# A change to a kernel

A Trainium2 kernel in Tile. Each change is traced through the code before it is run; then its result is given, and at the end why.

## The inputs

From the reference program:

~~~python
D_MODEL = 1024
BATCH = 1
SEQ = 1024
DEPTH = 1
D_MIX = D_MODEL
CONV_CH = D_MIX // 2
CONV_GROUPS = 8
N_HEADS = 8
HEAD_DIM = 64
ATT_CH = N_HEADS * HEAD_DIM
CONV_WIDTH = 31
GRID_W = 64
MAX_KH = 8
KW = 16
EPS = 1e-6
PROJ_OUT = 3 * CONV_CH + 4 * ATT_CH
kernel_name = "hybrid_conformer_conv_natten_block"
_first_inputs = setup_inputs
_narrow_inputs = setup_inputs
_drawn_inputs = setup_inputs
def setup_inputs(seed: int = 0) -> dict:
    key = jax.random.key(seed)
    ks = jax.random.split(key, 16)
    f32 = jnp.float32
    nrm = lambda k, s: jax.random.normal(k, s, f32)
    return {
        "x": nrm(ks[0], (BATCH, SEQ, D_MODEL)),
        "ln_g": 1.0 + 0.01 * nrm(ks[1], (DEPTH, D_MODEL)),
        "w_in": nrm(ks[2], (DEPTH, D_MODEL, PROJ_OUT)) * D_MODEL ** -0.5,
        "b_in": 0.01 * nrm(ks[3], (DEPTH, PROJ_OUT)),
        "dw_w": nrm(ks[4], (DEPTH, CONV_WIDTH, CONV_CH)) * CONV_WIDTH ** -0.5,
        "dw_b": 0.01 * nrm(ks[5], (DEPTH, CONV_CH)),
        "cln_g": 1.0 + 0.01 * nrm(ks[6], (DEPTH, CONV_CH)),
        "cln_b": 0.01 * nrm(ks[7], (DEPTH, CONV_CH)),
        "pw_w": nrm(ks[8], (DEPTH, CONV_CH, CONV_CH)) * CONV_CH ** -0.5,
        "pw_b": 0.01 * nrm(ks[9], (DEPTH, CONV_CH)),
        "rpb": 0.02 * nrm(ks[10], (DEPTH, N_HEADS, 2 * MAX_KH - 1, 2 * KW - 1)),
        "gn_conv_g": 1.0 + 0.01 * nrm(ks[11], (DEPTH, CONV_CH)),
        "gn_att_g": 1.0 + 0.01 * nrm(ks[12], (DEPTH, ATT_CH)),
        "w_out": nrm(ks[13], (DEPTH, D_MIX, D_MODEL)) * D_MIX ** -0.5,
        "final_g": 1.0 + 0.01 * nrm(ks[14], (D_MODEL,)),
    }
def setup_inputs(seed=0):
    import zlib
    import numpy as np
    out = dict(_first_inputs(seed))
    spreads = {}
    factors = {'ln_g': 5.827,
     'dw_b': 29.293,
     'cln_g': 62.635,
     'cln_b': 64.0,
     'pw_b': 45.797,
     'rpb': 8.0,
     'gn_conv_g': 62.548,
     'gn_att_g': 64.0,
     'final_g': 33.043,
     'b_in': 6.355}
    for name, (base, spread) in spreads.items():
        noise = np.random.default_rng([zlib.crc32(name.encode()), seed]).standard_normal(out[name].shape)
        drawn = base * np.exp(spread * noise) if base else spread * noise
        out[name] = __import__('jax').numpy.asarray(drawn.astype(out[name].dtype))
    for name, factor in factors.items():
        out[name] = (out[name] * factor).astype(out[name].dtype)
    return out
def setup_inputs(seed=0):
    out = dict(_narrow_inputs(seed))
    wider = {'cln_g': 8.97,
     'cln_b': 9.09,
     'pw_b': 8.93,
     'gn_conv_g': 8.89,
     'gn_att_g': 9.11,
     'final_g': 6.47}
    for name, times in wider.items():
        mean = out[name].mean()
        out[name] = (mean + times * (out[name] - mean)).astype(out[name].dtype)
    return out
def setup_inputs(seed=0):
    import zlib
    import numpy as np
    out = dict(_drawn_inputs(seed))
    spreads = {}
    factors = {}
    for name, (base, spread) in spreads.items():
        noise = np.random.default_rng([zlib.crc32(name.encode()), seed]).standard_normal(out[name].shape)
        drawn = base * np.exp(spread * noise) if base else spread * noise
        out[name] = __import__('jax').numpy.asarray(drawn.astype(out[name].dtype))
    for name, factor in factors.items():
        out[name] = (out[name] * factor).astype(out[name].dtype)
    return out
~~~

## The kernel

This version passes the check below. Parts that the changes do not touch are left out, as marked.

~~~python
from contextlib import ExitStack
from functools import partial
import concourse.bass as bass
import concourse.tile as tile
from concourse import mybir
from concourse.masks import make_identity
from concourse._compat import with_exitstack
F32 = mybir.dt.float32
F32R = mybir.dt.float32r
AF = mybir.ActivationFunctionType
ALU = mybir.AluOpType
ENG = mybir.EngineType
PSUM = bass.MemoryType.PSUM
DRAM = bass.MemoryType.DRAM
P = 128
D = 1024
T = 1024
NK = D // P
NT = T // P
C = 512
NC4 = C // P
GW = 64
ROWS = 16
KW = 16
KH = 8
TAPS = 31
EPS = 1e-6
NEG = -1e30
CH_A, CH_B, CH_ZC, CH_Q, CH_K, CH_V, CH_ZA = 0, 4, 8, 12, 16, 20, 24
V_LN, V_BIN, V_DWB, V_CLG, V_CLB, V_GNC, V_GNA, V_N = 0, 8, 36, 40, 44, 48, 52, 56
BLK = [(0, 3, 0), (1, 4, 1), (3, 4, 1), (5, 3, 2)]
BW = [24, 32, 24]
HF = [(0, 11), (4, 12)]
LEAD = "g0 g1 g2 q0 k0".split()
FILL = "g3 q1 k1 q2 k2 q3 a0 k3 a1 a2 c0 c1 c2".split()
N_PW = 16
XB = 2
B1, B4 = "tr", "ln"
KS = 4
PQ = 0.2
KHY = (0, 1)
BV = "pj"
PEL, PEA, PEB, MMO = 0.3, 0.15, 0.15, 0.0025
W_AHEAD = 12
TQ = 0.1
TURN = 0.02
QI = 0.1
LW = 10.9
SQ_DVE = (4,6)
def mk(t, offset, dims):
    return bass.AP(tensor=t.tensor, offset=t.offset + offset, ap=dims)
def size(ap):
    n = 1
    for d in ap.shape[1:]:
        n *= d
    return n
class Ring:
    def __init__(self, clock, n, slack=0.0):
        self.clock, self.free, self.slack = clock, [0.0] * n, slack
    def get(self):
        while not self.free:
            yield self.clock.now + 0.2
        t = min(self.free)
        self.free.remove(t)
        t += self.slack
        if t > self.clock.now:
            yield t
    def put(self, t=None):
        self.free.append(self.clock.now if t is None else t)
class Clock:
    HOP = 0.15
    def __init__(self, nc):
        self.nc, self.now, self.streams, self.q = nc, 0.0, [], {"act": 0.0, "dve": 0.0, "pool": 0.0}
        self.taps = iter(())
        self.jobs = []
    def spawn(self, gen, rank=0):
        i = sum(s[0] <= rank for s in self.streams)
        self.streams.insert(i, [rank, self.now, gen])
    def queue(self, e, cost, after):
        t = max(self.q[e], (self.now if after is None else after) + self.HOP) + cost
        self.q[e] = t
        return t
    def weave(self, done):
        while not done():
            while self.q["dve"] <= self.now + TQ and next(self.taps, None):
                pass
            while self.jobs and self.q["pool"] <= self.now + PQ and self.jobs[0][0] <= self.now + PQ:
                self.jobs.pop(0)[1]()
            s = next((s for s in self.streams if s[1] <= self.now + TURN), None)
            if s is None:
                self.now = min(s[1] for s in self.streams)
                continue
            try:
                t = next(s[2])
                s[1] = self.now if t is None else t
            except StopIteration:
                self.streams.remove(s)
    def mm(self, out, lhsT, rhs, start, stop):
        self.nc.tensor.matmul(out, lhsT=lhsT, rhs=rhs, start=start, stop=stop)
        self.now += max(64, size(out)) / 2400 + MMO
    def tp(self, out, in_, identity):
        self.nc.tensor.transpose(out=out, in_=in_, identity=identity)
        self.now += 0.108
    def act(self, after=None, /, **k):
        ptr = sum(not isinstance(k.get(a, 0.0), float) for a in ("scale", "bias")) + ("accum_out" in k)
        self.nc.scalar.activation(**k)
        return self.queue("act", 0.07 + 0.00084 * size(k["out"]) + 0.09 * ptr, after)
    def dve(self, fn, after=None, rate=1.0, /, **k):
        getattr(self.nc.vector, fn)(**k)
        return self.queue("dve", 0.065 + 0.00106 * rate * size(k.get("out", k.get("in_"))), after)
    def gps(self, fn, cost, after=None, /, **k):
        getattr(self.nc.gpsimd, fn)(**k)
        return self.queue("pool", cost, after)
@with_exitstack
def block(ctx: ExitStack, tc: tile.TileContext, x, vecs, w_in, dw_w, pw_w, pw_b, rpb, w_out, final_g, out):
    nc = tc.nc
    pool = lambda name, bufs, **k: ctx.enter_context(tc.tile_pool(name=name, bufs=bufs, **k))
    const = pool("const", 1)
    hnp = pool("hn", 16)
    wrp = pool("wr", 1)
    whp = pool("wh", 2)
    wlp = pool("wl", 2)
    yp = pool("y", 1)
    big = pool("big", 16)
    att = pool("att", 1)
    sm = pool("small", 4)
    ps = pool("ps", 2, space=PSUM)
    dr = pool("dr", 1, space=DRAM)
    ck = Clock(nc)
    ring = lambda n: Ring(ck, n)
    r_u, r_raw, r_w, r_x, r_uh, r_ul, r_gz, r_y = ring(16), ring(1), ring(2), ring(XB), ring(1), ring(0), ring(1), ring(1)
    r_pt, r_os = ring(2), ring(2)
    bring = lambda n: Ring(ck, n, PEB)
    r_pj, r_s, r_tr, r_o, r_ln = bring(2), bring(2), bring(2), bring(1), bring(1)
    RB, NB = {"pj": r_pj, "s": r_s, "tr": r_tr, "o": r_o, "ln": r_ln}, {"pj": 2, "s": 2, "tr": 2, "o": 1, "ln": 1}
    r_hn, r_hy = ring(0), ring(0)
    def U(name, dt=F32, shape=(P, 1024)):
        return big.tile(list(shape), dt, tag="u", name=name)
    def half_tile(tag, name, dt=F32, bufs=1):
        return att.tile([P, 512], dt, tag=tag, bufs=bufs, name=name)
    X = lambda name: half_tile("x", name, bufs=XB)
    def bank(tag, name, bufs=2):
        return ps.tile([P, 512], F32, tag=tag, bufs=bufs, name=name)
    in_order = tc.manual_schedule(engines={ENG.PE, ENG.Activation, ENG.DVE, ENG.Pool, ENG.SP})
    in_order.__enter__()
    mhalf = const.tile([P, 8], F32, name="mhalf")
    nc.gpsimd.memset(mhalf, -0.5)
    x2 = x[0]
    out2 = out[0]
    warm = const.tile([P, 1], F32, name="warm")
    nc.vector.memset(warm, 0.0)
    nc.scalar.activation(out=warm, in_=warm, func=AF.Tanh)
    ident = const.tile([P, P], F32, name="ident")
    make_identity(nc, ident)
    acc = yp.tile([P, NC4, T], F32, name="acc")
    xt = [U(f"x{t}") for t in range(NT)]
    def xload(t):
        nc.sync.dma_start(out=xt[t], in_=x2[t * P:(t + 1) * P, :])
    of = {"g": (CH_B, CH_A), "q": (CH_Q,), "k": (CH_K, CH_V), "a": (CH_ZA,), "c": (CH_ZC,), "p": ()}
    order = [c + int(f[1:]) for f in LEAD + FILL for c in of[f[0]]] + [CH_ZC + 3, CH_ZA + 3]
    def wraw(n):
        c = order[n]
        raw = wrp.tile([P, NK, P], F32, tag="wr", name=f"wr{c}")
        nc.sync.dma_start(out=raw, in_=w_in[0][:, c * P:(c + 1) * P].rearrange("(k p) n -> p k n", p=P))
        return raw
    def wtiles(n):
        c = order[n]
        return (whp.tile([P, NK, P], F32R, tag="wh", name=f"wh{c}"),
                wlp.tile([P, NK, P], F32R, tag="wl", name=f"wl{c}"))
    for t in range(4):
        xload(t)
    raw0 = wraw(0)
    for t in range(4, NT):
        xload(t)
    land = [4.5, 5.9, 7.4, 8.9, 11.8, 13.3, 14.7, 16.2]
    land_w = LW
    vec = half_tile("uh", "vec")[:V_N, :P]
    nc.scalar.dma_start(out=vec, in_=vecs)
    dwr = half_tile("ul", "dwr")[:TAPS, :C]
    nc.sync.dma_start(out=dwr, in_=dw_w[0])
    pwb = const.tile([P, C], F32, name="pwb")
    nc.sync.dma_start(out=pwb, in_=pw_b[0].partition_broadcast(P))
    cols = const.tile([P, V_N], F32, name="cols")
    pv = bank("tr", "pv")
    nc.tensor.transpose(out=pv[:, :V_N], in_=vec, identity=ident[:V_N, :V_N])
    nc.vector.tensor_copy(out=cols, in_=pv[:, :V_N])
    col = lambda r: cols[:, r:r + 1]
    hcols = const.tile([P, V_N], F32, name="hcols")
    nc.vector.tensor_scalar(out=hcols, in0=cols, scalar1=0.5, scalar2=None, op0=ALU.mult)
    hcol = lambda r: hcols[:, r:r + 1]
    dwc = const.tile([P, NC4, 32], F32, name="dwc")
    def tap_cols():
        yield 19.0
        yield from r_tr.get()
        pd = bank("tr", "pd")
        for c in range(NC4):
            ck.tp(pd[:, c * 32:c * 32 + TAPS], dwr[:, c * P:(c + 1) * P], ident[:TAPS, :TAPS])
        t = ck.dve("tensor_scalar", out=dwc[:, :, :TAPS],
                   in0=pd[:, :NC4 * 32].rearrange("p (c k) -> p c k", k=32)[:, :, :TAPS], scalar1=0.5, scalar2=None,
                   op0=ALU.mult)
        r_tr.put(t)
        r_ul.put(t)
    hi = [hnp.tile([P, T], F32R, tag="hn", name=f"hi{k}") for k in range(NK)]
    lo = [hnp.tile([P, T], F32R, tag="hn", name=f"lo{k}") for k in range(NK)]
    x_ready, hn_ready = {}, {}
    def x_tile(t):
        yield land[t]
        ss = sm.tile([P, 1], F32, tag="ss", name=f"ss{t}")
        rs = sm.tile([P, 1], F32, tag="rs", name=f"rs{t}")
        eng = "dve" if t in SQ_DVE else "act"
        while t >= 4 and ck.q[eng] > ck.now + QI:
            yield ck.now + 0.1
        if t in SQ_DVE:
            e = ck.dve("scalar_tensor_tensor", out=acc[:, t % 4, :], in0=xt[t], scalar=1.0 / 1024.0, in1=xt[t],
                       op0=ALU.mult, op1=ALU.mult, accum_out=ss)
        else:
            e = ck.act(out=acc[:, t % 4, :], in_=xt[t], func=AF.Square, scale=1.0 / 32.0, accum_out=ss)
        yield e
        ck.gps("tensor_scalar", 0.2, e, out=rs, in0=ss, scalar1=EPS, scalar2=None, op0=ALU.add)
        e = ck.gps("tensor_tensor", 0.47, 0.0, out=rs, in0=rs, in1=mhalf[:, :1], op=ALU.pow)
        yield e
        x_ready[t] = ck.dve("tensor_scalar", e, 0.55, out=xt[t], in0=xt[t], scalar1=rs, scalar2=None, op0=ALU.mult)
    def turned(h):
        todo_ = list(range(NK))
        for group in ((("tr", "tr", "s", "s", "o", "ln"),) if h == 0 else ()) + (("tr",), ("s",)) * NK:
            ks, todo_ = todo_[:len(group)], todo_[len(group):]
            pts = []
            for k, tag in zip(ks, group):
                yield from RB[tag].get()
                pts.append((k, tag, bank(tag, f"px{h}_{k}", NB[tag])))
            for j in range(4):
                t = 4 * h + j
                while t not in x_ready:
                    yield ck.now + 0.1
                if x_ready[t] + ck.HOP > ck.now:
                    yield x_ready[t] + ck.HOP
                for k, tag, pt in pts:
                    ck.tp(pt[:, j * P:(j + 1) * P], xt[t][:, k * P:(k + 1) * P], ident)
                    if j == 3:
                        sl = slice(512 * h, 512 * h + 512)
                        e = ck.act(out=hi[k][:, sl], in_=pt, func=AF.Copy, scale=col(V_LN + k))
                        ck.spawn(low(h, k, pt, sl, e, RB[tag]), -1)
            yield
        for _ in range(4):
            r_u.put()
    def all_turned():
        for h in range(2):
            yield from turned(h)
    def low(h, k, pt, sl, t, r):
        yield t
        t = ck.dve("scalar_tensor_tensor", t, out=lo[k][:, sl], in0=pt, scalar=col(V_LN + k),
                   in1=hi[k][:, sl].bitcast(F32), op0=ALU.mult, op1=ALU.subtract)
        r.put(t)
        hn_ready[k, h] = t
    bias = []
    for t in range(3):
        bias.append([const.tile([P, HF[h][1], BW[t]], F32, name=f"bias{t}_{h}") for h in range(2)])
    prob = [[const.tile([P, 4, ROWS, 8], F32, name=f"prob{h}_{a}") for a in range(2)] for h in range(2)]
    for b in sum(bias, []):
        nc.gpsimd.memset(b, NEG)
    for b in sum(prob, []):
        nc.gpsimd.memset(b, 0.0)
    ck.q["pool"] = 5.0
    ready = {}
    def split(raw, whi, wlo, after=None, eng="pool"):
        t = ck.act(after, out=whi, in_=raw, func=AF.Copy)
        k = dict(out=wlo, in0=raw, in1=whi.bitcast(F32), op=ALU.subtract)
        return ck.gps("tensor_tensor", 0.1 + 0.0022 * size(raw), t, **k) if eng == "pool" else ck.dve("tensor_tensor", t, **k)
    def prefetch():
        for n in range(len(order)):
            if n < W_AHEAD or "pw" in state:
                yield from r_raw.get()
                raw, end = (wraw(n), ck.now + 4.0) if n else (raw0, land_w)
                yield from r_w.get()
            else:
                yield from r_w.get()
                yield from r_raw.get()
                raw, end = wraw(n), ck.now + 4.0
            whi, wlo = wtiles(n)
            yield end
            for k0 in range(0, NK, KS):
                kk = slice(k0, k0 + KS)
                t = ck.act(out=whi[:, kk, :], in_=raw[:, kk, :], func=AF.Copy)
                ck.jobs.append((t, partial(low_weight, n, raw, whi, wlo, kk)))
                yield
    def low_weight(n, raw, whi, wlo, kk):
        k = dict(out=wlo[:, kk, :], in0=raw[:, kk, :], in1=whi[:, kk, :].bitcast(F32), op=ALU.subtract)
        t = ck.gps("tensor_tensor", 0.1 + 0.0022 * KS * P, **k)
        ready.setdefault(n, (whi, wlo, []))[2].extend([t] * KS)
        if kk.stop == NK:
            r_raw.put(t)
    def weight(c):
        n = order.index(c)
        while n not in ready:
            yield ck.now + 0.2
        return ready[n]
    def proj(w, h, name, order=None, tag="pj"):
        whi, wlo, wt = w
        sl = slice(512 * h, 512 * h + 512)
        def tok(a):
            return a[:, sl] if order is None else a[:, sl].rearrange(
                "p (r b c) -> p b r c", c=order, b=GW // order)
        yield from RB[tag].get()
        pj = bank(tag, name, NB[tag])
        for k in range(NK):
            while (k, h) not in hn_ready or k >= len(wt):
                yield ck.now + 0.1
            if max(hn_ready[k, h], wt[k]) > ck.now:
                yield max(hn_ready[k, h], wt[k])
            ck.mm(pj, whi[:, k, :], tok(hi[k]), k == 0, False)
            ck.mm(pj, whi[:, k, :], tok(lo[k]), False, False)
            ck.mm(pj, wlo[:, k, :], tok(hi[k]), False, k == NK - 1)
            if k < NK - 1:
                yield
        return pj, sl
    CLS = ((0, 0, 8, False), (4, 0, 11, True), (8, 4, 12, True), (12, 8, 8, False))
    rows = []
    state = {"bias": False}
    def bias_rows():
        yield from r_uh.get()
        rp = half_tile("uh", "rp")[:120, :31]
        nc.sync.dma_start(out=rp, in_=rpb[0].rearrange("h a b -> (h a) b"))
        yield from r_gz.get()
        neg = half_tile("gz", "neg")
        ck.gps("memset", 0.3, ap=neg, constant=NEG)
        yield 19.0
        e = ck.gps("tensor_scalar", 0.2, out=rp, in0=rp, scalar1=8.0, scalar2=None, op0=ALU.mult)
        yield e
        rp8 = dr.tile([8, 15, 31], F32, name="rp8")
        nc.sync.dma_start(out=rp8.rearrange("h a b -> (h a) b"), in_=rp)
        ab = []
        for t in range(3):
            w = BW[t]
            a = dr.tile([8, 16, 15, w], F32, name=f"ab{t}")
            nc.sync.dma_start(out=a.rearrange("h c r w -> (h c) (r w)"), in_=neg[:, :15 * w])
            ab.append(a)
            yield ck.now + 1.0
        yield ck.now + 2.5
        r_uh.put()
        r_gz.put()
        for t, c0, n in ((0, 8, 8), (1, 0, 16), (2, 0, 9)):
            w = BW[t]
            for h in range(8):
                dst = mk(ab[t], ((h * 16 + c0) * 15) * w, [[15 * w + 1, n], [w, 15], [1, 16]])
                src = mk(rp8, h * 15 * 31 + 7, [[0, n], [31, 15], [1, 16]])
                nc.sync.dma_start(out=dst, in_=src)
                yield ck.now + 0.3
        for t, start, cs in ((0, 0, range(8)), (2, 8, range(9, 16))):
            for c in cs:
                nc.sync.dma_start(out=ab[t][:, c, :, start:start + 16], in_=rp8[:, :, 15 - c:31 - c])
                yield ck.now + 0.3
        for t in range(3):
            w = BW[t]
            yield from r_y.get()
            a0 = att.tile([P, 2, 512], F32, tag="ytok", bufs=1, name=f"abn{t}")
            full, part = (a0[:, e, :16 * w].rearrange("p (r c) -> p r c", c=w) for e in range(2))
            nc.sync.dma_start(out=full[:, 1:16, :], in_=ab[t].rearrange("h c r w -> (h c) r w"))
            ck.gps("memset", 0.5, ap=part, constant=NEG)
            yield ck.now + 3.0
            ck.gps("tensor_copy", 0.6, out=part[:, 4:12, :], in_=full[:, 4:12, :])
            rows.append([])
            for r0, k0, n, mid in CLS:
                f = dr.tile([4, 8, 16, n * w], F32, name=f"row{t}_{r0}")
                for r in range(4):
                    o = k0 - (r0 + r) + KH
                    src = (part if mid else full)[:, o:o + n, :]
                    nc.sync.dma_start(out=f[r].rearrange("h c e -> (h c) e"),
                                      in_=src.rearrange("p r c -> p (r c)"))
                    yield ck.now + 0.3
                rows[t].append(f)
            yield ck.now + 2.5
            r_y.put()
        for t in range(3):
            yield from load_bias(0, t)
            state["bias"] = True
    def load_bias(head, t):
        for (r0, k0, n, _), f in zip(CLS, rows[t]):
            hf, rq = divmod(r0, 8)
            k0 -= HF[hf][0]
            nc.sync.dma_start(out=bias[t][hf][16 * rq:16 * rq + 64, k0:k0 + n, :].rearrange("p r c -> p (r c)"),
                              in_=f[:, head])
            yield ck.now + 0.7
    u, conv_end = [], [0.0] * 8
    def taps(j, lo_, hi_):
        t = ck.dve("tensor_scalar", None, 0.5, out=acc[:, j, lo_:hi_], in0=u[j][:, lo_:hi_],
                   scalar1=dwc[:, j, 15:16], scalar2=col(V_DWB + j), op0=ALU.mult, op1=ALU.add)
# ... lines 387 to 398 left out
        if hi_ == T:
            r_u.put(t)
    todo = []
    def all_taps():
        n = 0
        while True:
            live = todo[:2]
            if len(live) > 1 and live[0][0] == NC4 - 1:
                live = live[:1]
            if not live:
                yield False
                continue
            n += 1
            one = live[n % len(live)]
            if next(one[1], None) is None:
                todo.remove(one)
            else:
                yield True
    def glu(j):
        yield from r_u.get()
        uj = U(f"glu{j}")
        sgs, ws = {}, {}
        for e, h in ((0, 0), (1, 0), (0, 1), (1, 1)) if j == 0 else ((0, 0), (0, 1), (1, 0), (1, 1)):
            c = (CH_B, CH_A)[e] + j
            ws[e] = yield from weight(c)
            pj, sl = yield from proj(ws[e], h, f"p{'ba'[e]}{j}_{h}")
            if e == 0:
                yield from r_x.get()
                sgs[h] = X(f"sg{j}_{h}")
                t = ck.act(out=sgs[h], in_=pj, func=AF.Tanh, scale=0.5, bias=hcol(V_BIN + c))
                r_pj.put(t)
            else:
                t = ck.act(out=uj[:, sl], in_=pj, func=AF.Identity, bias=col(V_BIN + c))
                r_pj.put(t)
                ck.spawn(glu_out(j, h, uj, sgs[h], t), -1)
            if h:
                r_w.put()
            yield
    def glu_out(j, h, uj, sg, t):
        yield t
        sl = slice(512 * h, 512 * h + 512)
        t = ck.dve("scalar_tensor_tensor", t, out=uj[:, sl], in0=sg, scalar=1.0, in1=uj[:, sl], op0=ALU.add,
                   op1=ALU.mult)
        r_x.put(t)
        if h:
            u.append(uj)
            for part in ((0, T),) if j < NC4 - 1 else ((0, 512), (512, T)):
                todo.append((j, taps(j, *part)))
    pair = {}
    A, B = slice(0, 64), slice(64, 128)
    def query(i):
        for _ in range(2):
            yield from r_u.get()
        q = [U(f"q{i}_{a}", F32R) for a in range(2)]
        pair[i] = [q, None, None, None, [[], []]]
        wq = yield from weight(CH_Q + i)
        bq = col(V_BIN + CH_Q + i)
        for h in range(2):
            pq, sl = yield from proj(wq, h, f"pq{i}_{h}", 16)
            ck.spawn(q_out(i, q, pq, sl, bq), -1)
            if h:
                r_w.put()
            yield
    def kv(i):
        bk, bv = col(V_BIN + CH_K + i), col(V_BIN + CH_V + i)
        for _ in range(4):
            yield from r_u.get()
# ... lines 466 to 487 left out
    def copy(out, in_):
        nc.sync.dma_start(out=out.bitcast(F32), in_=in_.bitcast(F32))
# ... lines 490 to 524 left out
    def v_out(i, vt, t):
        for _ in range(2):
# ... lines 527 to 530 left out
        for g4 in range(2):
            yield from RB[BV].get()
            pt = ps.tile([P, 4, 2, 64], F32, tag=BV, bufs=NB[BV], name=f"pvt{i}_{g4}")
# ... lines 534 to 543 left out
        pair[i][3] = v, t
    def group_scale(src, ms, sq, sums=None):
        g = sq.rearrange("p (g d) -> p g d", d=64)
        t = ck.act(out=g, in_=src, func=AF.Square, scale=0.125)
# ... lines 548 to 558 left out
    def grid(ap):
        return ap.rearrange("p (r c) -> p r c", c=GW)
    blocks = [(i, a, b) for i in range(4) for a in range(2) for b in range(4)]
    sumss, p_ready, ya, at = {}, {}, {}, [-1]
    def scores(n):
        i, a, b = blocks[n]
        while i not in pair or len(pair[i][4][a]) < 4 or not state["bias"]:
            yield ck.now + 0.2
        q, kh, kl, _, _ = pair[i]
# ... lines 568 to 571 left out
        ks = slice(8 * g0, 8 * g0 + w)
# ... lines 573 to 585 left out
    def softmax(n, sps):
# ... lines 587 to 589 left out
        if b == 0:
            sumss[head] = sm.tile([P, 8], F32, tag="sums", bufs=2, name=f"sums{head}")
        mins = []
        for hf in range(2):
            mx = sm.tile([P, 1], F32, tag="mx", name=f"mx{head}_{b}_{hf}")
# ... lines 595 to 608 left out
    def attention():
        yield from scores(0)
        for n, (i, a, b) in enumerate(blocks):
# ... lines 612 to 619 left out
            if b == 0 and a == 0:
                yield from r_y.get()
                ytok = att.tile([P, 8, 2, 64], F32, tag="ytok", bufs=1, name=f"ytok{i}")
# ... lines 623 to 658 left out
            os_ = att.tile([P, 256], F32, tag="os", bufs=2, name=f"os{head}_{b}")
# ... lines 660 to 673 left out
    def head_out(i, a, ytok, po):
        ms = sm.tile([P, 8], F32, tag="ms", name=f"ams{2 * i + a}")
# ... lines 676 to 700 left out
    def pw_load():
        while at[0] < N_PW:
            yield ck.now + 0.5
        for a in range(2):
# ... lines 705 to 709 left out
            raw = wrp.tile([P, 2, C], F32, tag="wr", name=f"pwr{a}")
# ... lines 711 to 720 left out
    def pointwise(t):
# ... lines 722 to 732 left out
        st = sm.tile([P, 6], F32, tag="st", name=f"st{t}")
        mv = sm.tile([P, 2], F32, tag="mv", name=f"mv{t}")
# ... lines 735 to 741 left out
        rs = sm.tile([P, 1], F32, tag="rs", name=f"lrs{t}")
# ... lines 743 to 757 left out
        th = half_tile("ul", f"th{t}")
# ... lines 759 to 762 left out
        uh, ul = half_tile("uh", f"uh{t}", F32R), half_tile("ul", f"ul{t}", F32R)
# ... lines 764 to 782 left out
        ms = sm.tile([P, 8], F32, tag="ms", name=f"cms{t}")
        y3 = y.rearrange("p (g d) -> p g d", d=64)
        e = yield from group_scale(y3, ms, half_tile("ul", f"csq{t}"))
# ... lines 786 to 797 left out
    def y_ready(c, h):
        if c < CH_Q:
            while any(t not in ln_end for t in range(4 * h, 4 * h + 4)):
                yield ck.now + 0.3
            yield max(ln_end[t] for t in range(4 * h, 4 * h + 4))
            return acc[:, c % 4, :]
        while c - CH_ZA not in ya:
            yield ck.now + 0.3
        y, t = ya[c - CH_ZA]
        yield t
        return y
    def gated(y, pz, c, h, banks):
        yield from r_gz.get()
        th = half_tile("gz", f"gz{c}_{h}")
        t1 = ck.act(out=th, in_=pz, func=AF.Tanh, scale=0.5, bias=hcol(V_BIN + c))
        yield t1
        t = ck.dve("scalar_tensor_tensor", t1, out=y, in0=pz, scalar=col(V_BIN + c), in1=y, op0=ALU.add, op1=ALU.mult)
        banks.put(t)
        t = ck.dve("scalar_tensor_tensor", t, out=y, in0=th, scalar=1.0, in1=y, op0=ALU.add, op1=ALU.mult)
        r_gz.put(t)
        return t
    def gate(c, h):
        wz = yield from weight(c)
        tag = "s" if c == CH_ZC + 2 else "pj"
        pz, sl = yield from proj(wz, h, f"pz{c}_{h}", None, tag)
        if h:
            r_w.put()
        ck.spawn(gate_out(pz, sl, c, h, RB[tag]), -1)
        yield
    def gate_out(pz, sl, c, h, banks):
        y = yield from y_ready(c, h)
        yield from gated(y[:, sl], pz, c, h, banks)
    def work(items):
        does = {"g": glu, "q": query, "k": kv}
        n = 0
        while n < len(items):
            f, i = items[n][0], int(items[n][1:])
            n += 1
            if f == "p":
                while "pw_slots" not in state:
                    yield ck.now + 0.2
            elif f in does:
                yield from does[f](i)
            elif f == "a" or items[n:n + 1] != [f"c{i + 1}"]:
                for h in range(2):
                    yield from gate((CH_ZA if f == "a" else CH_ZC) + i, h)
# ... lines 844 to 848 left out
    def fill():
        yield from work(FILL)
        state["fill"] = True
    def lead():
        yield from work(LEAD)
        ck.spawn(attention(), 1)
        ck.spawn(fill(), 5)
        state["lead"] = True
    del r_u.free[8:]
    ck.taps = all_taps()
    for t in range(NT):
        ck.spawn(x_tile(t), -2 if t < 4 else 1)
    ck.spawn(all_turned(), 0)
    ck.spawn(tap_cols(), -1)
    ck.spawn(prefetch(), -1)
    ck.spawn(bias_rows(), 2)
    ck.spawn(lead(), 5)
    ck.weave(lambda: "lead" in state)
    ck.spawn(pw_load(), 0)
    ck.weave(lambda: "fill" in state and 3 in ya)
    woh, wol, xr, ysp = {}, {}, {}, {}
    K_BIG, r_five, r_xr = 2, ring(5), ring(2)
    raws = []
    def out_raws():
        for k in K_OUT:
            yield from r_five.get()
            yield from r_u.get()
            raws.append((U(f"wor{k}"), max(ck.now, raws[-1][1] - 2.5 if raws else 0) + 4.0))
            nc.sync.dma_start(out=raws[-1][0], in_=w_out[0][k * P:(k + 1) * P, :])
            yield
    def out_weights():
        for n, k in enumerate(K_OUT):
            while len(raws) <= n:
                yield ck.now + 0.2
            raw, land = raws[n]
            r = r_u if n < K_BIG else r_hn
            for _ in range(2):
                yield from r.get()
            if n < K_BIG:
                hi_, lo_ = U(f"woh{k}", F32R), U(f"wol{k}", F32R)
            else:
                hi_, lo_ = (hnp.tile([P, D], F32R, tag="hn", name=f"wo{s}{k}") for s in "hl")
# ... lines 891 to 896 left out
    LATE = (3, 7)
    K_OUT = [k for k in range(NK) if k not in LATE] + list(LATE)
# ... lines 899 to 906 left out
        ws = []
# ... lines 908 to 927 left out
    def split_y(t):
        tsl = slice(t * P, (t + 1) * P)
        if t % 4 < 2:
            yield from r_hy.get()
            yield from r_hy.get()
            yh, yl = (hnp.tile([P, NK, P], F32R, tag="hn", name=f"y{s}{t}") for s in "hl")
# ... lines 934 to 941 left out
    def parts(t, es):
        yh, yl = yts[t]
        for e, src in es:
            a = ck.act(out=yh[:, e, :], in_=src, func=AF.Copy)
            yield a
            a = ck.dve("tensor_tensor", a, out=yl[:, e, :], in0=src, in1=yh[:, e, :].bitcast(F32), op=ALU.subtract)
            for k in range(3) if e == slice(0, 3) else (e,):
                ysp[t, k] = yh, yl, a
    def split_late(t):
        tsl = slice(t * P, (t + 1) * P)
        for e, src in ((3, acc[:, 3, tsl]), (7, ya[3][0][:, tsl])):
            while (e, t // 4) not in last or t not in yts:
                yield ck.now + 0.2
            yield last[e, t // 4]
            yield from parts(t, [(e, src)])
    yts = {}
    def out_tiles():
        for t in range(NT):
            yield from split_y(t)
    def out_late():
        for t in range(NT):
            yield from split_late(t)
    def x_again():
        for t in range(NT):
            yield from r_xr.get()
            yield from r_u.get()
            xr[t] = U(f"xr{t}")
            nc.sync.dma_start(out=xr[t], in_=x2[t * P:(t + 1) * P, :])
    def out_mm(po, t, k, sl):
        while (t, k) not in ysp or k not in woh:
            yield ck.now + 0.1
        yh, yl, a = ysp[t, k]
        yield max(a, woh[k][1])
        ck.mm(po, yh[:, k, :], woh[k][0][:, sl], k == K_OUT[0], False)
        ck.mm(po, yh[:, k, :], wol[k][:, sl], False, False)
        ck.mm(po, yl[:, k, :], woh[k][0][:, sl], False, k == K_OUT[-1])
    def pieces(t):
        ends = (0, 512, 768, 1024) if t == NT - 1 else (0, 512, 1024)
        return [slice(a, b) for a, b in zip(ends, ends[1:])]
    def finish(t, n, sl, po, ss):
        while t not in xr:
# ... lines 983 to 986 left out
        junk = half_tile(("uh", "ul")[n % 2], f"oj{t}_{n}")[:, :size(po)]
# ... lines 988 to 996 left out
        rs = sm.tile([P, 1], F32, tag="rs", name=f"ors{t}")
# ... lines 998 to 1010 left out
    def out_proj():
        tags = ("tr", "tr", "s", "s", "o", "ln", "pj", "pj")
        i = 0
        for ts in ((0, 1), (2,), (3,), (4,), (5,), (6,), (7,)):
            po, ss = {}, {}
            for t in ts:
                ss[t] = sm.tile([P, 3], F32, tag="st", name=f"oss{t}")
# ... lines 1018 to 1031 left out
            else:
                t = ts[0]
                for n, sl in enumerate(pieces(t)):
                    for k in K_OUT:
                        yield from out_mm(po[t, n][0], t, k, sl)
                    ck.spawn(finish(t, n, sl, po[t, n][0], ss[t]), -1)
                    RB[po[t, n][1]].put(ck.now + 1.0)
                    yield
            for t in ts:
                for _ in range(2):
                    (r_hy if t % 4 < 2 else r_u).put()
    fgs = []
    def final_rows():
        yield from r_u.get()
        fgs.append(U("fg"))
        nc.sync.dma_start(out=fgs[0], in_=final_g.partition_broadcast(P))
    state["out"] = -1
    ck.spawn(out_raws(), -1)
    ck.spawn(out_weights(), -1)
    ck.spawn(final_rows(), -1)
    ck.spawn(final_gates(), 5)
    ck.weave(lambda: bool(fgs))
    fg = fgs[0]
    ck.spawn(out_tiles(), 0)
    ck.spawn(out_late(), 0)
    ck.spawn(x_again(), 0)
    ck.spawn(out_proj(), 6)
    ck.weave(lambda: state["out"] == NT - 1 and len(ck.streams) == 0)
    in_order.__exit__(None, None, None)
_VECS = ["ln_g", "b_in", "dw_b", "cln_g", "cln_b", "gn_conv_g", "gn_att_g"]
_INS = ["x", "vecs", "w_in", "dw_w", "pw_w", "pw_b", "rpb", "w_out", "final_g"]
def kernel(**inputs):
    import numpy as np
    import concourse.bacc as bacc
    from concourse.bass_utils import run_bass_kernel_spmd
    nc = bacc.Bacc("TRN2", target_bir_lowering=False, num_devices=1)
    inputs = dict(inputs, vecs=np.concatenate([np.asarray(inputs[n])[0].reshape(-1, P) for n in _VECS]))
    arrays, args = {}, []
    for name in _INS:
        a = np.ascontiguousarray(inputs[name])
        arrays[f"in_{name}"] = a
        args.append(nc.dram_tensor(f"in_{name}", a.shape, mybir.dt.from_np(a.dtype), kind="ExternalInput").ap())
    o = nc.dram_tensor("out_0", (1, T, D), F32, kind="ExternalOutput").ap()
    with tile.TileContext(nc) as tc:
        block(tc, *args, o)
    r = run_bass_kernel_spmd(nc, [arrays], core_ids=[0])
    return r.results[0]["out_0"]
~~~

## The check

Each version is built for the chip and then run in the instruction-level simulator with its race detector on. The run must end, and the outputs must be finite and agree with the reference within bounds. A version can fail by a data race, a semaphore race, a deadlock, NaN or inf, wrong values, a read of memory that it has not written, or a refusal by the build. The simulator fills memory that was never written with NaN and refuses most reads of bytes that still belong to an earlier tile. Tile gives a tile its slot at its first write; tiles of one tag take their slots in the order in which the code first writes them, while other ready work may be reordered; a deadlock over slots is found when the kernel is built.

## Change 1, to the kernel above

~~~diff
--- before.py
+++ after.py
@@ -44,9 +44,7 @@
 W_AHEAD = 12
 TQ = 0.1
 TURN = 0.02
-QI = 0.1
-LW = 10.9
-SQ_DVE = (4,6)
+RAW = ((0, 0), (1, 0), (0, 1))
 def mk(t, offset, dims):
     return bass.AP(tensor=t.tensor, offset=t.offset + offset, ap=dims)
 def size(ap):
@@ -112,7 +110,7 @@
         getattr(self.nc.gpsimd, fn)(**k)
         return self.queue("pool", cost, after)
 @with_exitstack
-def block(ctx: ExitStack, tc: tile.TileContext, x, vecs, w_in, dw_w, pw_w, pw_b, rpb, w_out, final_g, out):
+def block(ctx: ExitStack, tc: tile.TileContext, x, xt, vecs, w_in, taps_w, pw_w, pw_b, rpb, w_out, final_g, out):
     nc = tc.nc
     pool = lambda name, bufs, **k: ctx.enter_context(tc.tile_pool(name=name, bufs=bufs, **k))
     const = pool("const", 1)
@@ -128,7 +126,7 @@
     dr = pool("dr", 1, space=DRAM)
     ck = Clock(nc)
     ring = lambda n: Ring(ck, n)
-    r_u, r_raw, r_w, r_x, r_uh, r_ul, r_gz, r_y = ring(16), ring(1), ring(2), ring(XB), ring(1), ring(0), ring(1), ring(1)
+    r_u, r_raw, r_w, r_x, r_uh, r_ul, r_gz, r_y = ring(16), ring(1), ring(2), ring(XB), ring(1), ring(1), ring(1), ring(1)
     r_pt, r_os = ring(2), ring(2)
     bring = lambda n: Ring(ck, n, PEB)
     r_pj, r_s, r_tr, r_o, r_ln = bring(2), bring(2), bring(2), bring(1), bring(1)
@@ -153,105 +151,104 @@
     ident = const.tile([P, P], F32, name="ident")
     make_identity(nc, ident)
     acc = yp.tile([P, NC4, T], F32, name="acc")
-    xt = [U(f"x{t}") for t in range(NT)]
-    def xload(t):
-        nc.sync.dma_start(out=xt[t], in_=x2[t * P:(t + 1) * P, :])
+    xc = [U(f"xc{k}") for k in range(NK)]
+    def xload(k0, n, h):
+        for k in range(k0, k0 + n):
+            nc.sync.dma_start(out=xc[k][:, 512 * h:512 * h + 512], in_=xt[k][:, 512 * h:512 * h + 512])
+    def tload(t):
+        nc.sync.dma_start(out=acc[:, t % 4, :], in_=x2[t * P:(t + 1) * P, :])
     of = {"g": (CH_B, CH_A), "q": (CH_Q,), "k": (CH_K, CH_V), "a": (CH_ZA,), "c": (CH_ZC,), "p": ()}
     order = [c + int(f[1:]) for f in LEAD + FILL for c in of[f[0]]] + [CH_ZC + 3, CH_ZA + 3]
     def wraw(n):
         c = order[n]
         raw = wrp.tile([P, NK, P], F32, tag="wr", name=f"wr{c}")
-        nc.sync.dma_start(out=raw, in_=w_in[0][:, c * P:(c + 1) * P].rearrange("(k p) n -> p k n", p=P))
+        nc.sync.dma_start(out=raw, in_=w_in[c])
         return raw
     def wtiles(n):
         c = order[n]
         return (whp.tile([P, NK, P], F32R, tag="wh", name=f"wh{c}"),
                 wlp.tile([P, NK, P], F32R, tag="wl", name=f"wl{c}"))
+    cols = const.tile([P, V_N], F32, name="cols")
+    nc.scalar.dma_start(out=cols, in_=vecs)
+    dwc = const.tile([P, NC4, 32], F32, name="dwc")
+    nc.scalar.dma_start(out=dwc, in_=taps_w)
+    raws0 = [wrp.tile([P, NK, P], F32, tag="wr", name=f"wr{order[0]}"), U(f"wr{order[1]}", F32, (P, NK, P))]
+    land, at_ = {}, 0.0
+    def first(key, size, fn, *a):
+        nonlocal at_
+        fn(*a)
+        at_ += size
+        land[key] = 3.0 + 2.9 * at_
+    def wload(n, k0, m):
+        nc.sync.dma_start(out=raws0[n][:, k0:k0 + m, :], in_=w_in[order[n]][:, k0:k0 + m, :])
+    for h in range(2):
+        for k in range(NK):
+            first(("x", k, h), 0.25, xload, k, 1, h)
+            if h == 0 and k in (0, 3):
+                first(("w", 0, (k + 1) // 4), 0.25, wload, 0, 4 * (k // 3), 4)
+        if h == 0:
+            first(("w", 1, 0), 0.5, wload, 1, 0, NK)
     for t in range(4):
-        xload(t)
-    raw0 = wraw(0)
-    for t in range(4, NT):
-        xload(t)
-    land = [4.5, 5.9, 7.4, 8.9, 11.8, 13.3, 14.7, 16.2]
-    land_w = LW
-    vec = half_tile("uh", "vec")[:V_N, :P]
-    nc.scalar.dma_start(out=vec, in_=vecs)
-    dwr = half_tile("ul", "dwr")[:TAPS, :C]
-    nc.sync.dma_start(out=dwr, in_=dw_w[0])
+        first(("t", t), 0.5, tload, t)
     pwb = const.tile([P, C], F32, name="pwb")
     nc.sync.dma_start(out=pwb, in_=pw_b[0].partition_broadcast(P))
-    cols = const.tile([P, V_N], F32, name="cols")
-    pv = bank("tr", "pv")
-    nc.tensor.transpose(out=pv[:, :V_N], in_=vec, identity=ident[:V_N, :V_N])
-    nc.vector.tensor_copy(out=cols, in_=pv[:, :V_N])
     col = lambda r: cols[:, r:r + 1]
     hcols = const.tile([P, V_N], F32, name="hcols")
     nc.vector.tensor_scalar(out=hcols, in0=cols, scalar1=0.5, scalar2=None, op0=ALU.mult)
     hcol = lambda r: hcols[:, r:r + 1]
-    dwc = const.tile([P, NC4, 32], F32, name="dwc")
-    def tap_cols():
-        yield 19.0
-        yield from r_tr.get()
-        pd = bank("tr", "pd")
-        for c in range(NC4):
-            ck.tp(pd[:, c * 32:c * 32 + TAPS], dwr[:, c * P:(c + 1) * P], ident[:TAPS, :TAPS])
-        t = ck.dve("tensor_scalar", out=dwc[:, :, :TAPS],
-                   in0=pd[:, :NC4 * 32].rearrange("p (c k) -> p c k", k=32)[:, :, :TAPS], scalar1=0.5, scalar2=None,
-                   op0=ALU.mult)
-        r_tr.put(t)
-        r_ul.put(t)
+    nc.vector.tensor_scalar(out=dwc, in0=dwc, scalar1=0.5, scalar2=None, op0=ALU.mult)
     hi = [hnp.tile([P, T], F32R, tag="hn", name=f"hi{k}") for k in range(NK)]
     lo = [hnp.tile([P, T], F32R, tag="hn", name=f"lo{k}") for k in range(NK)]
-    x_ready, hn_ready = {}, {}
-    def x_tile(t):
-        yield land[t]
-        ss = sm.tile([P, 1], F32, tag="ss", name=f"ss{t}")
-        rs = sm.tile([P, 1], F32, tag="rs", name=f"rs{t}")
-        eng = "dve" if t in SQ_DVE else "act"
-        while t >= 4 and ck.q[eng] > ck.now + QI:
-            yield ck.now + 0.1
-        if t in SQ_DVE:
-            e = ck.dve("scalar_tensor_tensor", out=acc[:, t % 4, :], in0=xt[t], scalar=1.0 / 1024.0, in1=xt[t],
-                       op0=ALU.mult, op1=ALU.mult, accum_out=ss)
-        else:
-            e = ck.act(out=acc[:, t % 4, :], in_=xt[t], func=AF.Square, scale=1.0 / 32.0, accum_out=ss)
-        yield e
-        ck.gps("tensor_scalar", 0.2, e, out=rs, in0=ss, scalar1=EPS, scalar2=None, op0=ALU.add)
-        e = ck.gps("tensor_tensor", 0.47, 0.0, out=rs, in0=rs, in1=mhalf[:, :1], op=ALU.pow)
-        yield e
-        x_ready[t] = ck.dve("tensor_scalar", e, 0.55, out=xt[t], in0=xt[t], scalar1=rs, scalar2=None, op0=ALU.mult)
-    def turned(h):
-        todo_ = list(range(NK))
-        for group in ((("tr", "tr", "s", "s", "o", "ln"),) if h == 0 else ()) + (("tr",), ("s",)) * NK:
-            ks, todo_ = todo_[:len(group)], todo_[len(group):]
-            pts = []
-            for k, tag in zip(ks, group):
-                yield from RB[tag].get()
-                pts.append((k, tag, bank(tag, f"px{h}_{k}", NB[tag])))
+    raw_ready, hn_ready, rs_ready, raw_done = {}, {}, {}, {}
+    rsb = U("rsb")
+    def x_raw(k, h):
+        yield land["x", k, h]
+        sl = slice(512 * h, 512 * h + 512)
+        t = ck.act(out=hi[k][:, sl], in_=xc[k][:, sl], func=AF.Copy, scale=col(V_LN + k))
+        yield t
+        raw_ready[k, h] = ck.dve("scalar_tensor_tensor", t, out=lo[k][:, sl], in0=xc[k][:, sl], scalar=col(V_LN + k),
+                                 in1=hi[k][:, sl].bitcast(F32), op0=ALU.mult, op1=ALU.subtract)
+    def stats():
+        for h in range(2):
+            tag = ("o", "ln")[h]
+            yield from RB[tag].get()
+            pb = bank(tag, f"rsb{h}", NB[tag])
             for j in range(4):
                 t = 4 * h + j
-                while t not in x_ready:
-                    yield ck.now + 0.1
-                if x_ready[t] + ck.HOP > ck.now:
-                    yield x_ready[t] + ck.HOP
-                for k, tag, pt in pts:
-                    ck.tp(pt[:, j * P:(j + 1) * P], xt[t][:, k * P:(k + 1) * P], ident)
-                    if j == 3:
-                        sl = slice(512 * h, 512 * h + 512)
-                        e = ck.act(out=hi[k][:, sl], in_=pt, func=AF.Copy, scale=col(V_LN + k))
-                        ck.spawn(low(h, k, pt, sl, e, RB[tag]), -1)
+                yield land["t", t]
+                ss = sm.tile([P, 1], F32, tag="ss", name=f"ss{t}")
+                rs = sm.tile([P, 1], F32, tag="rs", name=f"rs{t}")
+                e = ck.act(out=acc[:, j, :], in_=acc[:, j, :], func=AF.Square, scale=1.0 / 32.0, accum_out=ss)
+                if h == 0:
+                    tload(t + 4)
+                    land["t", t + 4] = max(land.get(("t", t + 3), 0.0), e + 3.0) + 1.5
+                yield e
+                ck.gps("tensor_scalar", 0.25, e, out=rs, in0=ss, scalar1=EPS, scalar2=None, op0=ALU.add)
+                e = ck.gps("tensor_tensor", 0.57, 0.0, out=rs, in0=rs, in1=mhalf[:, :1], op=ALU.pow)
+                yield e + PEA
+                ck.tp(pb[:, j * P:(j + 1) * P], rs.broadcast_to([P, P]), ident)
+            e = ck.act(out=rsb[:, 512 * h:512 * h + 512], in_=pb, func=AF.Copy)
+            RB[tag].put(e)
+            rs_ready[h] = e
+    def normalise(h):
+        while h not in raw_done or h not in rs_ready:
+            yield ck.now + 0.1
+        yield rs_ready[h]
+        sl = slice(512 * h, 512 * h + 512)
+        for k in range(NK):
+            t = ck.dve("scalar_tensor_tensor", out=xc[k][:, sl], in0=xc[k][:, sl], scalar=col(V_LN + k), in1=rsb[:, sl],
+                       op0=ALU.mult, op1=ALU.mult)
+            ck.spawn(split_x(k, h, sl, t), -1)
             yield
-        for _ in range(4):
-            r_u.put()
-    def all_turned():
-        for h in range(2):
-            yield from turned(h)
-    def low(h, k, pt, sl, t, r):
-        yield t
-        t = ck.dve("scalar_tensor_tensor", t, out=lo[k][:, sl], in0=pt, scalar=col(V_LN + k),
-                   in1=hi[k][:, sl].bitcast(F32), op0=ALU.mult, op1=ALU.subtract)
-        r.put(t)
+    def split_x(k, h, sl, t):
+        yield t
+        t = ck.act(t, out=hi[k][:, sl], in_=xc[k][:, sl], func=AF.Copy)
+        yield t
+        q = dict(out=lo[k][:, sl], in0=xc[k][:, sl], in1=hi[k][:, sl].bitcast(F32), op=ALU.subtract)
+        t = ck.gps("tensor_tensor", 1.4, t, **q) if k % 2 else ck.dve("tensor_tensor", t, **q)
         hn_ready[k, h] = t
+        if h:
+            r_u.put(t)
     bias = []
     for t in range(3):
         bias.append([const.tile([P, HF[h][1], BW[t]], F32, name=f"bias{t}_{h}") for h in range(2)])
@@ -260,7 +257,7 @@
         nc.gpsimd.memset(b, NEG)
     for b in sum(prob, []):
         nc.gpsimd.memset(b, 0.0)
-    ck.q["pool"] = 5.0
+    ck.q["pool"] = 5.2
     ready = {}
     def split(raw, whi, wlo, after=None, eng="pool"):
         t = ck.act(after, out=whi, in_=raw, func=AF.Copy)
@@ -269,8 +266,9 @@
     def prefetch():
         for n in range(len(order)):
             if n < W_AHEAD or "pw" in state:
-                yield from r_raw.get()
-                raw, end = (wraw(n), ck.now + 4.0) if n else (raw0, land_w)
+                if n != 1:
+                    yield from r_raw.get()
+                raw, end = (wraw(n), ck.now + 4.0) if n > 1 else (raws0[n], 0.0)
                 yield from r_w.get()
             else:
                 yield from r_w.get()
@@ -280,6 +278,8 @@
             yield end
             for k0 in range(0, NK, KS):
                 kk = slice(k0, k0 + KS)
+                if n < 2:
+                    yield land["w", n, 0 if n else k0 // 4]
                 t = ck.act(out=whi[:, kk, :], in_=raw[:, kk, :], func=AF.Copy)
                 ck.jobs.append((t, partial(low_weight, n, raw, whi, wlo, kk)))
                 yield
@@ -288,13 +288,13 @@
         t = ck.gps("tensor_tensor", 0.1 + 0.0022 * KS * P, **k)
         ready.setdefault(n, (whi, wlo, []))[2].extend([t] * KS)
         if kk.stop == NK:
-            r_raw.put(t)
+            (r_u if n == 1 else r_raw).put(t)
     def weight(c):
         n = order.index(c)
         while n not in ready:
             yield ck.now + 0.2
         return ready[n]
-    def proj(w, h, name, order=None, tag="pj"):
+    def proj(w, h, name, order=None, tag="pj", x_ready=hn_ready):
         whi, wlo, wt = w
         sl = slice(512 * h, 512 * h + 512)
         def tok(a):
@@ -303,10 +303,10 @@
         yield from RB[tag].get()
         pj = bank(tag, name, NB[tag])
         for k in range(NK):
-            while (k, h) not in hn_ready or k >= len(wt):
+            while (k, h) not in x_ready or k >= len(wt):
                 yield ck.now + 0.1
-            if max(hn_ready[k, h], wt[k]) > ck.now:
-                yield max(hn_ready[k, h], wt[k])
+            if max(x_ready[k, h], wt[k]) > ck.now:
+                yield max(x_ready[k, h], wt[k])
             ck.mm(pj, whi[:, k, :], tok(hi[k]), k == 0, False)
             ck.mm(pj, whi[:, k, :], tok(lo[k]), False, False)
             ck.mm(pj, wlo[:, k, :], tok(hi[k]), False, k == NK - 1)
@@ -421,20 +421,50 @@
         for e, h in ((0, 0), (1, 0), (0, 1), (1, 1)) if j == 0 else ((0, 0), (0, 1), (1, 0), (1, 1)):
             c = (CH_B, CH_A)[e] + j
             ws[e] = yield from weight(c)
-            pj, sl = yield from proj(ws[e], h, f"p{'ba'[e]}{j}_{h}")
-            if e == 0:
-                yield from r_x.get()
-                sgs[h] = X(f"sg{j}_{h}")
-                t = ck.act(out=sgs[h], in_=pj, func=AF.Tanh, scale=0.5, bias=hcol(V_BIN + c))
-                r_pj.put(t)
+            if (e, j) in RAW:
+                tag = ("pj", "s", "tr")[h if j == 0 else 2]
+                pj, sl = yield from proj(ws[e], h, f"p{'ba'[e]}{j}_{h}", None, tag, raw_ready)
+                if (e, j) == RAW[-1]:
+                    raw_done[h] = True
+                ck.spawn((raw_a if e else raw_b)(j, h, c, uj, sgs, pj, sl, RB[tag]), -1)
             else:
-                t = ck.act(out=uj[:, sl], in_=pj, func=AF.Identity, bias=col(V_BIN + c))
-                r_pj.put(t)
-                ck.spawn(glu_out(j, h, uj, sgs[h], t), -1)
+                pj, sl = yield from proj(ws[e], h, f"p{'ba'[e]}{j}_{h}")
+                if e == 0:
+                    yield from r_x.get()
+                    sgs[h] = X(f"sg{j}_{h}")
+                    t = ck.act(out=sgs[h], in_=pj, func=AF.Tanh, scale=0.5, bias=hcol(V_BIN + c))
+                    r_pj.put(t)
+                else:
+                    t = ck.act(out=uj[:, sl], in_=pj, func=AF.Identity, bias=col(V_BIN + c))
+                    r_pj.put(t)
+                    ck.spawn(glu_out(j, h, uj, sgs, t), -1)
             if h:
                 r_w.put()
             yield
-    def glu_out(j, h, uj, sg, t):
+    def raw_b(j, h, c, uj, sgs, pj, sl, banks):
+        while h not in rs_ready:
+            yield ck.now + 0.1
+        yield rs_ready[h]
+        yield from r_x.get()
+        sg = X(f"sg{j}_{h}")
+        t = ck.dve("tensor_tensor", out=sg, in0=pj, in1=rsb[:, sl], op=ALU.mult)
+        banks.put(t)
+        yield t
+        ck.act(t, out=sg, in_=sg, func=AF.Tanh, scale=0.5, bias=hcol(V_BIN + c))
+        sgs[h] = sg
+    def raw_a(j, h, c, uj, sgs, pj, sl, banks):
+        while h not in rs_ready:
+            yield ck.now + 0.1
+        yield rs_ready[h]
+        t = ck.dve("tensor_tensor", out=uj[:, sl], in0=pj, in1=rsb[:, sl], op=ALU.mult)
+        banks.put(t)
+        yield t
+        t = ck.act(t, out=uj[:, sl], in_=uj[:, sl], func=AF.Identity, bias=col(V_BIN + c))
+        yield from glu_out(j, h, uj, sgs, t)
+    def glu_out(j, h, uj, sgs, t):
+        while h not in sgs:
+            yield ck.now + 0.1
+        sg = sgs[h]
         yield t
         sl = slice(512 * h, 512 * h + 512)
         t = ck.dve("scalar_tensor_tensor", t, out=uj[:, sl], in0=sg, scalar=1.0, in1=uj[:, sl], op0=ALU.add,
@@ -854,12 +884,13 @@
         ck.spawn(attention(), 1)
         ck.spawn(fill(), 5)
         state["lead"] = True
-    del r_u.free[8:]
+    del r_u.free[6:]
     ck.taps = all_taps()
-    for t in range(NT):
-        ck.spawn(x_tile(t), -2 if t < 4 else 1)
-    ck.spawn(all_turned(), 0)
-    ck.spawn(tap_cols(), -1)
+    for h in range(2):
+        for k in range(NK):
+            ck.spawn(x_raw(k, h), -2)
+        ck.spawn(normalise(h), -1)
+    ck.spawn(stats(), -1)
     ck.spawn(prefetch(), -1)
     ck.spawn(bias_rows(), 2)
     ck.spawn(lead(), 5)
@@ -1059,13 +1090,19 @@
     ck.weave(lambda: state["out"] == NT - 1 and len(ck.streams) == 0)
     in_order.__exit__(None, None, None)
 _VECS = ["ln_g", "b_in", "dw_b", "cln_g", "cln_b", "gn_conv_g", "gn_att_g"]
-_INS = ["x", "vecs", "w_in", "dw_w", "pw_w", "pw_b", "rpb", "w_out", "final_g"]
+_INS = ["x", "xt", "vecs", "w_in", "taps", "pw_w", "pw_b", "rpb", "w_out", "final_g"]
 def kernel(**inputs):
     import numpy as np
     import concourse.bacc as bacc
     from concourse.bass_utils import run_bass_kernel_spmd
     nc = bacc.Bacc("TRN2", target_bir_lowering=False, num_devices=1)
-    inputs = dict(inputs, vecs=np.concatenate([np.asarray(inputs[n])[0].reshape(-1, P) for n in _VECS]))
+    a = {n: np.asarray(v) for n, v in inputs.items()}
+    inputs = dict(
+        a,
+        xt=a["x"][0].T.reshape(NK, P, T),
+        vecs=np.concatenate([a[n][0].reshape(-1, P) for n in _VECS]).T,
+        w_in=a["w_in"][0].reshape(NK, P, -1, P).transpose(2, 1, 0, 3),
+        taps=np.pad(a["dw_w"][0], ((0, 1), (0, 0))).reshape(32, NC4, P).transpose(2, 1, 0))
     arrays, args = {}, []
     for name in _INS:
         a = np.ascontiguousarray(inputs[name])
~~~

### Trace

1. The diff, hunk by hunk.
   - Constants: `QI`, `LW`, `SQ_DVE` go; `RAW = ((0, 0), (1, 0), (0, 1))` of (e, j) comes.
   - Signature: `xt` and `taps_w` are added, `dw_w` goes. `r_ul` becomes `ring(1)`.
   - Loads: eight `xc` tiles of tag "u" hold transposed x. `tload` puts token rows in `acc`. `raws0` is one "wr" tile and one "u" tile. `cols` and `dwc` come by DMA.
   - `x_tile`, `turned`, `low`, `tap_cols` are replaced by `x_raw`, `stats`, `normalise`, `split_x`. `rsb` is a "u" tile; `stats` uses banks "o" and "ln".
   - `prefetch`/`low_weight`: n = 0, 1 use `raws0`; n = 1 returns to `r_u`.
   - `proj` takes `x_ready`. `glu` gets raw paths on banks "pj", "s", "tr".
   - Spawns: `del r_u.free[6:]`. Host: re-laid inputs.

2. Host layouts.
   - `xt` is x[0].T as (8,128,1024): xt[k][p, t] = x[t, 128k+p], which is what `xc[k]` needs.
   - `w_in` as (8,128,28,128) transposed (2,1,0,3) gives [c][p][k][n], the old rearranged raw tile.
   - `vecs` is (56,128).T = (128,56), and 8+28+4·5 = 56 = V_N.
   - `taps` is padded to 32, (32,4,128) transposed to (128,4,32), matching `dwc`. Column 31 is zero and written. The factor 0.5 is kept by `nc.vector.tensor_scalar(out=dwc, in0=dwc, scalar1=0.5, ...)`.
   - The order of `_INS` matches the parameters. The local dict `a` is reused as a loop variable only after `inputs` is built.

3. The `first` loop by hand. At k=0, h=0 the key is ("w", 0, 0) and `wload(0, 0, 4)`; at k=3 the key is ("w", 0, 1) and `wload(0, 4, 4)`. Both halves of raw 0 are loaded, and raw 1 is loaded whole under ("w", 1, 0). `prefetch` asks `land["w", n, 0 if n else k0 // 4]` with k0 = 0 and 4: those keys exist. `at_` is a local of `block`, so `nonlocal at_` is legal. Every `("x", k, h)` and `("t", 0..3)` is set; `("t", 4..7)` is set in `stats` h=0, before h=1 reads it.

4. Slots of "u". Eight `xc`, `raws0[1]` and `rsb` are 10 of 16, and `del r_u.free[6:]` leaves 6. Returned: 8 from `split_x` at h=1 and 1 from `low_weight` n=1, so 15 circulate; `rsb` is never returned. Can the loss of one block anything? In the lead, g0, g1, g2 take 3 and q0 takes 2. k0 wants 4, then 1, and its `v_out` 2, with 1 left plus 9 coming back; eight of those returns rest on raw projections and `stats`, and none on k0. In the output part the visible holders are raws (5), two pairs of wo tiles (4), `xr` (2), `fg` (1), y pairs (4). Raws are transient, and the others come to 11. Lines of `attention`, `kv`, `head_out` and `out_weights` are left out, so the peak there cannot be formed; nothing printed shows a need for all 16 together.

5. Is an `xc[k]` slot returned while an access to it is still to be emitted? The put is at h=1 after the subtract. `x_raw` emissions precede, since `raw_done[1]` follows a projection which waits on every `raw_ready[k, 1]`. For `split_x(k, 0)`: `normalise(0)` is released by `raw_done[0]`, one projection (24 matmuls, about 5 in clock units) before `raw_done[1]`, and `rs_ready[0]` comes before `rs_ready[1]`. Both halves go through the same monotone DVE and ACT queues, so half 0 is emitted first.

6. "wr" has one slot. n=0 takes `r_raw`; n=1 skips it by `if n != 1`; n=2 waits for the put at the last half of `low_weight` n=0. So `wraw(2)` comes after the last read of raw 0. `r_w` is taken by both n, and "wh"/"wl" hold two each; b0 and a0 are put back at h=1 after their projections are emitted.

7. Overwriting `hi`/`lo`. Which projections read raw values? In `glu(0)`: b0 h0, a0 h0, b0 h1, a0 h1; in `glu(1)`: b1 h0, b1 h1. `raw_done[h]` is set after b1's projection of h, the last of them. `normalise(h)` waits on it, and `split_x` then writes `hi[k][:, sl]`. The next user, a1, takes the default `hn_ready`, a dict created before `proj` is defined. Tile orders the write after the emitted reads.

8. Banks. Raw projections: j=0,h=0 on both "pj", j=0,h=1 on both "s", j=1 on both "tr"; `stats` on "o" then "ln". Six projections therefore need no release before `rs_ready`. Does `stats` depend on any of them? It waits only on `land["t", t]` and its own bank, so no circle. a1 needs a "pj" bank, which `raw_b(0, 0)` or `raw_a(0, 0)` frees after `rs_ready[0]`.

9. The "x" slots number two. `sg0_0` and `sg1_0` may both be taken while `sg0_1` waits on `rs_ready[1]`. `sg0_0` is returned by `glu_out(0, 0)`. At `rs_ready[1]`, `raw_b(0, 1)` stands before `raw_b(1, 1)` in the stream list, having been spawned earlier at equal rank. Even in the other order, `sg1_0` returns from `glu_out(1, 0)`, which needs only half-0 data. No circle is left.

10. `u.append(uj)` relies on j order because `taps` reads `u[j]`. Could `glu_out(1, 1)` precede `glu_out(0, 1)`? The former needs a1's projection of half 1, which needs all eight `hn_ready[k, 1]`. Those come from `normalise(1)`, after `rs_ready[1]`, through sixteen further half-tile passes plus a projection. `raw_a(0, 1)` needs a multiply, an ACT pass and the sigmoid tile after the same event. The modelled margin is several units, so the order holds.

11. `stats`. `acc[:, j, :]` is squared in place with `accum_out=ss`; for h=0 `tload(t + 4)` refills the slice, emitted after the read, so Tile makes the DMA wait. The SP queue stalls there on earlier ACT work. `rs` is read as `rs.broadcast_to([P, P])`: in[p, i] = rs[p], so the transpose gives out[i, n] = rs[n], each partition holding all token scales. Four transposes into one bank accumulate nothing; the Trainium skill's PSUM page says packed transposes each with first_mm are fine for that reason. They are fp32 in and out. A step of 0 in a free dimension is an ordinary access pattern; whether the operand has this method by this name is not shown by the printed lines.

12. Arithmetic. Raw: (x·g)W·rs equals the projection of x·g·rs, since rs depends on the token only and tokens are the output columns, the same columns as `rsb[:, sl]`. Then tanh(0.5·v + 0.5·b) and Identity with bias, as before. Normalised: xc·g·rs, split in hi and lo. `raw_a` and `raw_b` read one PSUM input and one SBUF input, which the Trainium skill's PSUM page permits on VectorE. GpSimd in `split_x` touches SBUF only.

13. Removed blocks. `vec` and `dwr` no longer use "uh" and "ul"; `r_ul` starts with its slot since `tap_cols`, which used to return it, is gone. The old `r_u.put` in `turned` is replaced by step 4. `hcols` and the `dwc` scaling read DMA-written tiles, so nothing unwritten is read. `land` in `out_weights` is a local name.

14. Weighing. No certain fault was found. The riskiest new access is the rewriting of `hi`/`lo` under the raw projections, closed by `raw_done[h] = True` after `proj` for `RAW[-1]` and the wait in `normalise`. What remains is the 15-slot ring through unseen lines, and the broadcast operand of the transpose. The forecast is a pass.

Verdict before the run: it passes the check (chance of passing: 82 in 100).

### Result

The version passed the check. It also gave the right result on a Trainium2 chip.

## Why change 1 passed

A near version deadlocked:

~~~text
DeadlockException: Deadlock detected!
Tile pwr0_2550 (needed by I-2551, InstDMACopy from kernel.py::741) is waiting for a slot of tag 'wr' of pool 'wr' (bufs=1); all of that tag's slots are held by wr24_2529.
Tile pz24_0_2638 (needed by I-2639, InstMatmult from kernel.py::97) is waiting for a slot of tag 'pj' of pool 'ps' (bufs=2); all of that tag's slots are held by pq3_0_2556, pq3_1_2597.
If the tiles on a line above must be live at the same time, raise bufs= for their tag or give some of them another tag.
  line 1112, in kernel: with tile.TileContext(nc) as tc:
~~~

From that version to this one:

~~~diff
--- before.py
+++ after.py
@@ -267,5 +267,5 @@
         for n in range(len(order)):
             if n < W_AHEAD or "pw" in state:
-                if n > 1:
+                if n != 1:
                     yield from r_raw.get()
                 raw, end = (wraw(n), ck.now + 4.0) if n > 1 else (raws0[n], 0.0)
~~~

The easiest break is the count of tokens for the one-slot tag "wr". Raw 0 and `wraw(2)` share that slot, while raw 1 sits in a "u" tile. In `low_weight`, `(r_u if n == 1 else r_raw).put(t)` returns an `r_raw` token for n = 0, so n = 0 must first take one. `if n != 1:` does that: takes and puts match, and the one token is handed on only once the last read of the current raw tile is emitted.

The near version's `if n > 1:` lets n = 0 skip the take but still put. `ring(1)` then carries two tokens for one slot. The message shows the result: `pwr0_2550` needs tag 'wr' (bufs=1) while `wr24_2529` holds it. The load was evidently emitted before `wr24`'s last reads.

Engines are held in code order by `manual_schedule`, so that SP load likely blocks later SP copies. `pq3_0_2556` and `pq3_1_2597` then keep both 'pj' banks, and `pz24_0_2638` waits. The exact edges through `q_out` and `pw_load` are left out, so that closing of the cycle is likely, not shown. The deciding rule, tokens must not exceed slots, comes from the code; the message agrees with it. Before the change an unconditional `r_raw.get()` kept the balance.

The trace in hindsight. The forecast was right. Step 6 decided it: n=0 takes `r_raw`, n=1 skips, and `wraw(2)` follows the last read of raw 0. Step 14 named another access as riskiest, the rewriting of `hi`/`lo`.

Step 10 is false in "sixteen further half-tile passes": eight multiplies, eight copies and eight subtracts make 24, spread over three engines; the larger count does not narrow the margin claimed.

The result settles step 11's doubt over `rs.broadcast_to([P, P])`, which built and gave the right result on the chip. It also settles step 4's doubt whether 15 circulating "u" slots suffice. Step 4 rested on left-out lines for its peak; step 10's order was an estimate.

To carry over. When a change moves one load of a hand-counted one-slot tag elsewhere, match each `get` with its `put` for every index and check that the tokens never exceed `bufs`.
